# A change to a kernel

A Trainium2 kernel in Tile. Each change is traced through the code before it is run; then its result is given, and at the end why.

## The inputs

From the reference program:

~~~python
D_MODEL = 1024
BATCH = 1
SEQ = 1024
DEPTH = 2
GRID_W = 64
CTX_LEN = 256
N_GROUPS = 4
GROUP_HEADS = 4
GROUP_WIDTH = D_MODEL // N_GROUPS
HEAD_DIM = GROUP_WIDTH // GROUP_HEADS
D_MIX = N_GROUPS * GROUP_WIDTH
A_KV_HEADS = 2
B_KV_HEADS = 2
Q_BLOCK = 128
WINDOW = 128
WIN_BLOCK = 128
MLSTM_CHUNK = 64
NA_KH = 8
NA_KW = 16
D_FF = ((8 * D_MODEL // 3 + 127) // 128) * 128
CONV_W = 3
ROPE_THETA = 10000.0
EPS = 1e-6
NEG_INF = -1e30
SPLIT_SIZES = (GROUP_WIDTH, A_KV_HEADS * HEAD_DIM, A_KV_HEADS * HEAD_DIM,
               GROUP_WIDTH, B_KV_HEADS * HEAD_DIM, B_KV_HEADS * HEAD_DIM,
               GROUP_WIDTH, GROUP_WIDTH, GROUP_WIDTH, GROUP_WIDTH, 4 * GROUP_HEADS,
               GROUP_WIDTH, GROUP_WIDTH, GROUP_WIDTH)
D_IN = sum(SPLIT_SIZES)
kernel_name = 'hybrid_parallel_heads_dit_block'
_drawn_inputs = setup_inputs
def setup_inputs(seed: int = 0) -> dict:
    key = jax.random.key(seed)
    ks = jax.random.split(key, 24)
    nrm = jax.random.normal
    f32 = jnp.float32
    gate_noise = 0.1 * nrm(ks[10], (DEPTH, 4, GROUP_HEADS), f32)
    forget_bias = jnp.linspace(3.0, 6.0, GROUP_HEADS, dtype=f32)
    gate_bias = gate_noise + jnp.array([0.0, 1.0, 0.0, 1.0], f32)[None, :, None] * forget_bias[None, None, :]
    return {
        'x': nrm(ks[0], (BATCH, SEQ, D_MODEL), f32),
        'c': nrm(ks[1], (BATCH, D_MODEL), f32),
        'ctx': nrm(ks[2], (BATCH, CTX_LEN, D_MODEL), f32),
        'c_ctx': nrm(ks[3], (D_MODEL,), f32),
        'w_mod': nrm(ks[4], (DEPTH, D_MODEL, 6 * D_MODEL), f32) * (0.5 * D_MODEL ** -0.5),
        'b_mod': 0.02 * nrm(ks[5], (DEPTH, 6 * D_MODEL), f32),
        'g_norm1': 1.0 + 0.05 * nrm(ks[6], (DEPTH, D_MODEL), f32),
        'g_norm2': 1.0 + 0.05 * nrm(ks[7], (DEPTH, D_MODEL), f32),
        'w_in': nrm(ks[8], (DEPTH, D_MODEL, D_IN), f32) * D_MODEL ** -0.5,
        'a_q_gain': 1.0 + 0.05 * nrm(ks[9], (DEPTH, HEAD_DIM), f32),
        'a_k_gain': 1.0 + 0.05 * nrm(ks[11], (DEPTH, HEAD_DIM), f32),
        'b_sink': 0.5 * nrm(ks[12], (DEPTH, GROUP_HEADS), f32),
        'c_gate_bias': gate_bias.reshape(DEPTH, 4 * GROUP_HEADS),
        'd_rel_bias': 0.2 * nrm(ks[13], (DEPTH, GROUP_HEADS, 2 * NA_KH - 1, 2 * NA_KW - 1), f32),
        'g_group': 1.0 + 0.05 * nrm(ks[14], (DEPTH, D_MIX), f32),
        'w_out': nrm(ks[15], (DEPTH, D_MIX, D_MODEL), f32) * D_MIX ** -0.5,
        'w_up': nrm(ks[16], (DEPTH, D_MODEL, 2 * D_FF), f32) * D_MODEL ** -0.5,
        'conv_w': nrm(ks[17], (DEPTH, CONV_W, 2 * D_FF), f32) * CONV_W ** -0.5,
        'conv_b': 0.02 * nrm(ks[18], (DEPTH, 2 * D_FF), f32),
        'w_down': nrm(ks[19], (DEPTH, D_FF, D_MODEL), f32) * D_FF ** -0.5,
        'g_final': 1.0 + 0.05 * nrm(ks[20], (D_MODEL,), f32),
    }
def setup_inputs(seed=0):
    import zlib
    import numpy as np
    out = dict(_drawn_inputs(seed))
    spreads = {}
    factors = {'a_q_gain': 8.0, 'a_k_gain': 8.0, 'b_sink': 8.0, 'd_rel_bias': 4.971, 'conv_b': 5.552}
    for name, (base, spread) in spreads.items():
        noise = np.random.default_rng([zlib.crc32(name.encode()), seed]).standard_normal(out[name].shape)
        drawn = base * np.exp(spread * noise) if base else spread * noise
        out[name] = __import__('jax').numpy.asarray(drawn.astype(out[name].dtype))
    for name, factor in factors.items():
        out[name] = (out[name] * factor).astype(out[name].dtype)
    return out
~~~

## The kernel

This version passes the check below. Parts that the changes do not touch are left out, as marked.

~~~python
from contextlib import ExitStack
import numpy as np
import concourse.bass as bass
import concourse.tile as tile
from concourse import mybir
F32 = mybir.dt.float32
F32R = mybir.dt.float32r
BF16 = mybir.dt.bfloat16
AF = mybir.ActivationFunctionType
ALU = mybir.AluOpType
PSUM = bass.MemoryType.PSUM
AX = mybir.AxisListType
P = 128
D = 1024
KD = 8
NCTX = 256
NLAT = 1024
NTOK = NCTX + NLAT
NT = NTOK // P
HD = 64
# ... lines 21 to 28 left out
C_A = ("a", 0, 512)
# ... lines 30 to 33 left out
class Net:
# ... lines 35 to 38 left out
    def sb(self, stack, name, bufs=1, side=None):
        return stack.enter_context(self.tc.tile_pool(name=name, bufs=bufs, side=side, reuse_waits="tile"))
    def ps(self, stack, name, bufs=1, side=None):
        return stack.enter_context(self.tc.tile_pool(name=name, bufs=bufs, space=PSUM, side=side, reuse_waits="tile"))
    def split(self, hi, lo, src):
        nc = self.nc
        nc.scalar.copy(out=hi, in_=src)
        nc.vector.tensor_tensor(out=lo, in0=src, in1=f32v(hi), op=ALU.subtract)
    def weight(self, pool, src, eng, bufs, tag, raws=2, w=512):
        nc = self.nc
        raw = pool.tile([P, 512], F32, tag="raw", name="raw", bufs=raws)
        dst = raw[:, 0:w]
        if len(src.shape) == 3:
            dst = dst.rearrange("p (k f) -> p k f", k=src.shape[1])
# ... lines 53 to 55 left out
        nc.scalar.copy(out=hi[:, 0:w], in_=raw[:, 0:w])
# ... lines 57 to 65 left out
    def build(self):
        nc, a = self.nc, self.a
        with ExitStack() as st:
# ... lines 69 to 81 left out
            self.stat = c.tile([P, KD, 32], F32, name="stat")
# ... lines 83 to 94 left out
        self.sD_qk = tc.dram_tile([NT, P, 8, 2, HD], F32, name="sD_qk")
        self.sD_v = tc.dram_tile([NT, P, 256], F32, name="sD_v")
# ... lines 97 to 99 left out
    def cond_vector(self, st):
        nc, a = self.nc, self.a
        p = self.sb(st, "cv")
        pp = self.ps(st, "cvp")
        row = p.tile([16, P], F32, name="crow")
# ... lines 105 to 113 left out
        for l in range(2):
# ... lines 115 to 118 left out
            self.bm.append(self.const.tile([P, 48], F32, name=f"bm{l}"))
            nc.vector.tensor_copy(self.bm[l], tb)
        nc.vector.scalar_tensor_tensor(
            out=self.stat[:, :, 0:2].rearrange("p k v -> p v k"),
            in0=th.rearrange("p (v k) -> p v k", v=2), scalar=1.0,
            in1=h.rearrange("p (v k) -> p v k", v=2), op0=ALU.add, op1=ALU.mult)
    def vectors(self, l, st, pp, tag):
        nc, a = self.nc, self.a
        vp = self.vecp
        p = self.sb(st, f"vrow{l}")
        r1 = p.tile([112, P], F32, name="r1")
        r2 = p.tile([96, P], F32, name="r2")
        cw = a["conv_w"]
        nc.sync.dma_start(r1[0:24], a["gvec"][l])
        nc.sync.dma_start(r1[24:68], cw[l, 0].rearrange("(k p) -> k p", p=P))
        nc.sync.dma_start(r1[68:112], cw[l, 1].rearrange("(k p) -> k p", p=P))
        nc.sync.dma_start(r2[0:44], cw[l, 2].rearrange("(k p) -> k p", p=P))
        nc.sync.dma_start(r2[44:88], a["conv_b"][l].rearrange("(k p) -> k p", p=P))
        nc.sync.dma_start(r2[88:96], a["g_final"].rearrange("(k p) -> k p", p=P))
        t = pp.tile([P, 512], F32, tag=tag, name="vt")
# ... lines 139 to 141 left out
        nc.vector.tensor_copy(v, t[:, 0:208])
        for o in (24, 68, 112, 156):
            nc.vector.tensor_scalar(v[:, o + 22:o + 44], v[:, o + 22:o + 44], 0.5, None, ALU.mult)
        self.v = v
        self.g1, self.g2 = v[:, 0:8], v[:, 8:16]
        self.cw = [v[:, 24:68], v[:, 68:112], v[:, 112:156]]
        self.cb = v[:, 156:200]
        self.gf = v[:, 200:208]
# ... lines 150 to 166 stand in the diff
            nc.tensor.matmul(o[:, 8 * b:8 * b + 8], row[:, b * P:(b + 1) * P], self.sel8, start=True, stop=True)
        bm = self.bm[l][:, sec * 16:(sec + 1) * 16].rearrange("p (g b) -> p b g", b=4)
        for v in range(2):
            nc.vector.tensor_tensor(out=modT[:, sec * 16:(sec + 1) * 16, v].rearrange("p (g b) -> p b g", b=4),
                                    in0=o[:, 0:32].rearrange("p (b g v) -> p b g v", b=4, v=2)[:, :, :, v], in1=bm, op=ALU.add)
        yield 0.3
    def rstd_rows(self, xs, n, p, pp, tag):
        nc = self.nc
        nb = n // P
        acc = pp.tile([P, 512], F32, tag=tag + "a", name="ssq")
        for b in range(4):
            sq = p.tile([P, 2, n], F32, tag="nsq", name="nsq", bufs=2)
            nc.scalar.activation(out=sq, in_=xs[:, 2 * b:2 * b + 2], func=AF.Square)
            for j in range(2):
                k = 2 * b + j
                g = 32 * (k % 4)
                nc.tensor.matmul(acc[g:g + 32, 0:n], self.ones[:, 0:32], sq[:, j], start=(k < 4), stop=(k >= 4),
                                 skip_group_check=True)
        row = p.tile([P, n], F32, tag="nrow", name="nrow", bufs=2)
        nc.scalar.copy(out=row, in_=acc[:, 0:n])
        ss = pp.tile([P, 512], F32, tag=tag + "a", name="ss")
        for i in range(nb):
            nc.tensor.matmul(ss[:, i:i + 1], row[:, i * P:(i + 1) * P], self.mean, start=True, stop=True)
# ... lines 190 to 194 left out
    def normed(self, xs, n, t, p, pp, tag):
        nc = self.nc
        nb = n // P
        rs = self.rstd_rows(xs, n, p, pp, tag)
        bc = pp.tile([P, 512], F32, tag=tag, name="rsbc")
        dg = p.tile([P, nb, P], F32, tag="ndg", name="ndg", bufs=2)
        for i in range(nb):
            nc.vector.tensor_scalar(dg[:, i], self.ident, rs[:, i:i + 1], None, ALU.mult)
        nc.tensor.matmul(bc[:, 0:n], self.ones, dg.rearrange("p a b -> p (a b)"), start=True, stop=True)
        nc.vector.tensor_tensor(out=t, in0=xs, in1=bc[:, 0:n].unsqueeze(1).broadcast_to([P, KD, n]), op=ALU.mult)
    def modulated(self, t, outs, scale, bias):
        nc = self.nc
        for k in range(KD):
            if k % 2:
                nc.scalar.activation(out=t[:, k], in_=t[:, k], func=AF.Identity, scale=scale[:, k:k + 1], bias=bias[:, k:k + 1])
            else:
                nc.vector.tensor_scalar(t[:, k], t[:, k], scale[:, k:k + 1], bias[:, k:k + 1], ALU.mult, ALU.add)
        for cols, hi, lo in outs:
            self.split(hi, lo, t[:, :, cols])
    def layer(self, l):
        nc, a, tc = self.nc, self.a, self.tc
        need_ctx = l < 1
        self.l, self.need_ctx = l, need_ctx
# ... lines 218 to 230 stand in the diff
        self.phase3(l, modT)
    def open_x(self):
        self.xst = ExitStack()
        self.xp = self.sb(self.xst, "xT", side="right")
        self.xT = self.xp.tile([P, KD, NTOK], F32, tag="xT", name="xT")
    def load_x(self, i, p, pp, tag):
        nc, a = self.nc, self.a
        xi = p.tile([P, D], F32, tag="xi", name="xi")
        nc.sync.dma_start(xi, a["ctx"][0, i * P:(i + 1) * P] if i < 2 else a["x"][0, (i - 2) * P:(i - 1) * P])
        for g in range(2):
            t = pp.tile([P, 512], F32, tag=tag, name="xt")
# ... lines 242 to 244 left out
            dst = self.xT[:, 4 * g:4 * g + 4, i * P:(i + 1) * P]
            src4 = t.rearrange("p (k t) -> p k t", k=4)
            if g:
                nc.scalar.copy(out=dst, in_=src4)
            else:
                nc.vector.tensor_copy(dst, src4)
    def phase1(self, l, modT, dst):
        with ExitStack() as st:
            hp = self.sb(st, f"hT{l}")
            wp = self.sb(st, f"win{l}")
            self.p1c = self.sb(st, f"p1k{l}")
            pm = self.ps(st, f"p1m{l}", bufs=2)
            self.hT = [(hp.tile([P, KD, P], F32R, name=f"hh{i}"), hp.tile([P, KD, P], F32R, name=f"hl{i}")) for i in range(NT)]
            ep = self.sb(st, f"p1e{l}", bufs=2)
# ... lines 259 to 273 stand in the diff
            nrm = self.sb(s2, f"nrm{l}", bufs=1)
            np_ = self.ps(s2, f"nps{l}", bufs=2)
            if l == 0:
                mp = self.sb(s2, f"wmod{l}", bufs=6)
                mod = self.mod_section(l, 0, mp, pm, "mm", modT)
                xp = self.sb(s2, "xin")
            self.vectors(l, s2, pm, "mm")
            def first(i0):
                if l == 0:
                    for i in range(i0, i0 + 2):
                        self.load_x(i, xp, np_, "lx")
                xs = self.xT[:, :, i0 * P:(i0 + 2) * P]
                nc.sync.dma_start(self.sX[:, :, i0 * P:(i0 + 2) * P], xs)
                self.normed(xs, 256, xs, nrm, np_, "n")
            if l == 0:
                first(0)
                for _ in mod:
                    pass
            for i0 in range(0, NT, 2):
                if l > 0 or i0 > 0:
                    first(i0)
                if i0 == 0:
                    W = self.proj_weights(l, C_A, wp)
                    self.gains(l, self.p1c)
                    self.gates = self.p1c.tile([P, 2, NT, 8], F32, name="gates")
                    scale1 = self.vecp.tile([P, KD, 2], F32, tag="sc1", name="sc1")
                    nc.vector.scalar_tensor_tensor(out=scale1, in0=modT[:, 8:16, :], scalar=1.0,
                                                   in1=self.g1.unsqueeze(2).broadcast_to([P, KD, 2]),
                                                   op0=ALU.add, op1=ALU.mult)
                    sc = scale1.rearrange("p k v -> p v k")
                    sh = modT[:, 0:8, :].rearrange("p k v -> p v k")
                v = 1 if i0 < 2 else 0
                self.modulated(self.xT[:, :, i0 * P:(i0 + 2) * P],
                               [(slice((i - i0) * P, (i - i0 + 1) * P), *self.hT[i]) for i in (i0, i0 + 1)],
                               sc[:, v], sh[:, v])
                for _ in self.proj_tiles(l, C_A, W, (i0, i0 + 1), pm, ep):
                    pass
    def gains(self, l, c):
        nc, a = self.nc, self.a
        self.cos = c.tile([P, 8, HD], F32, name="cos")
        self.sin = c.tile([P, 8, HD], F32, name="sin")
        nc.sync.dma_start(self.cos, a["cos"])
        nc.sync.dma_start(self.sin, a["sin"])
        g = c.tile([P, 6, HD], F32, name="gain6")
        for h in range(6):
            src = a["a_q_gain"] if h < 4 else a["a_k_gain"]
            nc.sync.dma_start(g[:, h, :], src[l:l + 1, :].broadcast_to([P, HD]))
        nc.vector.tensor_scalar(g[:, 0:4], g[:, 0:4], 0.125, None, ALU.mult)
        self.gain6 = g
        self.gbias = c.tile([P, 16], F32, name="gbias")
        nc.sync.dma_start(self.gbias, a["c_gate_bias"][l:l + 1, :].broadcast_to([P, 16]))
    def proj_fill(self, l, chunks, wp, pm, ep):
        self.done = set()
        for c in chunks:
            yield from self.proj_tiles(l, c, self.proj_weights(l, c, wp), range(NT), pm, ep)
            self.done.add(c[0])
    def proj_weights(self, l, chunk, wp):
        nc, a = self.nc, self.a
        name, c0, w = chunk
        W = []
        for k in range(KD):
            hi, lo = self.weight(wp, a["w_in"][l, k * P:(k + 1) * P, c0:c0 + w], nc.gpsimd, 8, "w", w=w)
            W.append((hi, lo))
        return W
    def proj_tiles(self, l, chunk, W, tiles, pm, ep):
        name, c0, w = chunk
        need_ctx = self.need_ctx
        for i in tiles:
            x0, x1 = 0, w
            if i < 2 and not need_ctx:
                x0, x1 = {"a": (256, 512), "b": (256, 512), "c1": (256, 512), "c2": (0, 256)}.get(name, (0, w))
            ps = pm.tile([P, 512], F32, tag="mm", name="pj")
            hi, lo = self.hT[i]
            for k in range(KD):
                wh, wl = (w[:, x0:x1] for w in W[k])
                self.mm3(ps[:, x0:x1], [((hi[:, k], lo[:, k]), (wh, wl))], k == 0, k == KD - 1)
                yield 3 * max(x1 - x0, 256) * 0.42e-3
            getattr(self, "out_" + name)(i, ps, ep, i >= 2 or need_ctx)
    def rope(self, i, src, ep):
        nc = self.nc
        t = ep.tile([P, 6, HD], F32, tag="rt", name="rt")
        sv = self.sin[:, i - 2].rearrange("p (a b c) -> p a b c", a=2, b=2)
        s4 = src.rearrange("p h (a b c) -> p h a b c", a=2, b=2)
        t4 = t.rearrange("p h (a b c) -> p h a b c", a=2, b=2)
        for h in range(2):
            for b in range(2):
                nc.gpsimd.tensor_tensor(t4[:, :, h, b], s4[:, :, h, 1 - b],
                                        sv[:, h, b].unsqueeze(1).broadcast_to([P, 6, 16]), ALU.mult)
        nc.gpsimd.tensor_tensor(src, src, self.cos[:, i - 2].unsqueeze(1).broadcast_to([P, 6, HD]), ALU.mult)
        nc.gpsimd.tensor_tensor(src, src, t, ALU.add)
    def store_qk(self, dram, i, t, h0):
        for d in range(2):
            self.nc.sync.dma_start(dram[i, :, h0:6, d, :], t[:, h0:6])
    def out_a(self, i, ps, ep, full):
        nc = self.nc
        h0 = 0 if full else 4
        n = 6 - h0
        src = ps[:, h0 * HD:384].rearrange("p (h d) -> p h d", d=HD)
        sq = ep.tile([P, 6, HD], F32, tag="rt", name="sq")
        nc.scalar.activation(out=sq[:, h0:6], in_=src, func=AF.Square)
        ss = ep.tile([P, 6], F32, tag="ss6", name="ss6")
        nc.vector.tensor_reduce(out=ss[:, h0:6], in_=sq[:, h0:6], axis=AX.X, op=ALU.add)
# ... lines 376 to 382 stand in the diff
            self.rope(i, q, ep)
        self.store_qk(self.sA_qk, i, q, h0)
        v = ep.tile([P, P], F32, tag="v", name="v")
        nc.scalar.copy(out=v, in_=ps[:, 384:512])
        nc.sync.dma_start(self.sA_v[i], v)
# ... lines 388 to 394 stand in the diff
        if i >= 2:
            self.rope(i, q, ep)
        self.store_qk(self.sB_qk, i, q, h0)
        v = ep.tile([P, P], F32, tag="v", name="v")
        nc.scalar.copy(out=v, in_=ps[:, 384:512])
        nc.sync.dma_start(self.sB_v[i], v)
    def out_e1(self, i, ps, ep, full):
        nc = self.nc
        back = 1 - i if i < 2 else 11 - i
        for d, s in ((0, i), (1, back)):
            nc.vector.tensor_tensor(out=self.gates[:, d, s, :], in0=ps[:, 8 * d:8 * d + 8],
                                    in1=self.gbias[:, 8 * d:8 * d + 8], op=ALU.add)
        e = ep.tile([P, 512], F32, tag="st", name="e5")[:, 0:320].rearrange("p (h d) -> p h d", d=HD)
        nc.scalar.mul(out=e[:, 0:4], in_=ps[:, 16:272].rearrange("p (h d) -> p h d", d=HD), mul=0.125)
        nc.vector.tensor_copy(e[:, 4], ps[:, 272:336])
        for d in range(2):
            nc.sync.dma_start(self.sD_qk[i, :, 0:5, d, :], e)
    def out_e2(self, i, ps, ep, full):
        nc = self.nc
        e = ep.tile([P, 512], F32, tag="st", name="e7")
        nc.scalar.copy(out=e[:, 0:192], in_=ps[:, 0:192])
        nc.vector.tensor_copy(e[:, 192:448], ps[:, 192:448])
        for d in range(2):
            nc.sync.dma_start(self.sD_qk[i, :, 5:8, d, :], e[:, 0:192].rearrange("p (h d) -> p h d", d=HD))
        nc.sync.dma_start(self.sD_v[i], e[:, 192:448])
    def out_c1(self, i, ps, ep, full):
        nc = self.nc
        e = ep.tile([P, 512], F32, tag="st", name="ec")
        if full:
            nc.scalar.mul(out=e[:, 0:256], in_=ps[:, 0:256], mul=0.125)
        nc.vector.tensor_copy(e[:, 256:512], ps[:, 256:512])
        x0 = 0 if full else 256
        nc.sync.dma_start(self.sC[i, :, x0:512], e[:, x0:512])
    def out_c2(self, i, ps, ep, full):
        nc = self.nc
        e = ep.tile([P, 512], F32, tag="st", name="ec")
        nc.vector.tensor_copy(e[:, 0:256], ps[:, 0:256])
        if full:
# ... lines 433 to 444 stand in the diff
        pp = self.ps(st, f"cps{l}", side="right")
        R = 42
        rows = ((0, 10), (32, 42))
        sel20 = cp.tile([R, 20], F32, tag="sel20", name="sel20")
        nc.sync.dma_start(sel20, a["sel20"])
        selr = cp.tile([106, 20], F32R, tag="selr", name="selr")
        selr0 = cp.tile([106, 20], F32, tag="selr0", name="selr0")
        nc.sync.dma_start(selr0, a["sel106"])
        nc.vector.tensor_copy(selr, selr0)
        mask = cp.tile([P, 2, P], F32, tag="cmask0", name="cmask0")
        nc.sync.dma_start(mask, a["cmask"])
        maskb = cp.tile([P, 2, P], BF16, tag="cmask", name="cmask")
        nc.vector.tensor_copy(maskb, mask)
        idb = cp.tile([P, P], BF16, tag="idb", name="idb")
        nc.vector.tensor_copy(idb, self.ident)
        scal = cp.tile([P, 4, 4, 20], F32, tag="scal", name="scal")
        decb = cp.tile([P, 4, 20], F32, tag="decb", name="decb")
        MM = cp.tile([106, 512], F32R, tag="MM", name="MM")
        with ExitStack() as s2:
            rp = self.sb(s2, f"crow{l}", side="right")
            X = rp.tile([R, 8, P], F32, name="X")
            nc.gpsimd.memset(X, 0.0)
            for d, (r0, r1) in enumerate(rows):
                for g in range(2):
                    t = pp.tile([P, 512], F32, tag="c", bufs=self.c_bufs, name="gt")
# ... lines 470 to 528 left out
            nc.vector.scalar_tensor_tensor(out=MM[64:106], in0=Mf, scalar=-1.0, in1=f32v(MM[0:R]),
                                           op0=ALU.mult, op1=ALU.subtract)
# ... lines 531 to 538 left out
            for (r0, r1), e_ in zip(rows, (P - 1, 0)):
                nc.vector.tensor_copy(Me[r0:r1], M[r0:r1, :, e_])
            wE = cm
            nc.vector.tensor_tensor(out=wE, in0=A, in1=Me.unsqueeze(2).broadcast_to([R, 4, P]), op=ALU.subtract)
# ... lines 543 to 547 left out
            nc.vector.tensor_tensor(out=d80, in0=sel20.unsqueeze(1).broadcast_to([R, 4, 20]),
                                    in1=dec.unsqueeze(2).broadcast_to([R, 4, 20]), op=ALU.mult)
            yield 9.0
            db = pp.tile([P, 512], F32, tag="c", bufs=self.c_bufs, name="db")
            nc.tensor.matmul(db[:, 0:80], self.ones[0:R, :], d80.rearrange("p a b -> p (a b)"), start=True, stop=True)
            nc.vector.tensor_copy(decb, db[:, 0:80].rearrange("p (a b) -> p a b", a=4))
            tk = pp.tile([P, 512], F32, tag="c", bufs=self.c_bufs, name="tk")
            for q, t in enumerate((A, wI, eN, wE)):
                for h in range(4):
# ... lines 557 to 569 stand in the diff
            for d in range(2):
                n = at[d][s]
                runs.append(self.mlstm_chunk(d, s, n, n >= 2 or need_ctx, s < at[1 - d].index(n),
                                             wk, pp, scal, decb, MM, selr, maskb, idb, C[d], hf))
        for r in runs[0:2]:
            next(r)
        for j in range(0, 2 * NT, 2):
            for r in runs[j + 2:j + 4]:
                next(r)
            live = runs[j:j + 2]
            while live:
                for r in list(live):
                    if next(r, 0) == 0:
                        live.remove(r)
                    else:
                        yield 1.0
    def mlstm_chunk(self, d, s, n, want, first, wk, pp, scal, decb, MM, selr, maskb, idb, C, hf):
        nc = self.nc
        r = 10 * d + s
        x = wk.tile([P, 512], F32, tag="cx", name="cx", bufs=4)
        va = wk.tile([P, 4, 65], F32, tag="va", name="va", bufs=4)
# ... lines 591 to 595 left out
        yield 1
# ... lines 597 to 652 left out
        if s < NT - 1:
            kw = wk.tile([P, 4, HD], F32, tag="kw", name="kw")
            nc.vector.tensor_tensor(out=kw, in0=k, in1=scal[:, 3, :, r].unsqueeze(2).broadcast_to([P, 4, HD]), op=ALU.mult)
            dc = pp.tile([P, 512], F32, tag="c", bufs=self.c_bufs, name="dc")
# ... lines 657 to 680 left out
    def load_kv(self, kp, side, name, qk_d, v_d, nkv, h0):
        nc = self.nc
        KS = [kp.tile([P, NTOK], F32R, name=f"ks{j}") for j in range(nkv)]
        VS = [kp.tile([P, NT, P], F32R, name=f"vs{j}") for j in range(nkv)]
        with ExitStack() as s2:
            lp = self.sb(s2, name + "ld", side=side)
            bv, bk = 10 // nkv, 8 // nkv
            for i0 in range(0, NT, bv):
                vt = lp.tile([P, bv, nkv, HD], F32, tag="vt", name="vt")
                nc.sync.dma_start(vt.rearrange("p n h d -> p n (h d)"), v_d[i0:i0 + bv].rearrange("n p c -> p n c"))
                for j in range(nkv):
                    self.split(VS[j][:, i0:i0 + bv, 0:64], VS[j][:, i0:i0 + bv, 64:128], vt[:, :, j])
            for i0 in range(0, NT, bk):
                n = min(bk, NT - i0)
                kt = lp.tile([P, bk, nkv, P], F32, tag="kt", name="kt")
                for i in range(n):
                    nc.sync.dma_start(kt[:, i].rearrange("p h d -> p (h d)"),
                                      qk_d[i0 + i, :, h0:h0 + nkv].rearrange("p h u d -> p (h u d)"))
                for j in range(nkv):
                    t = self.asp.tile([P, 4, P], F32, tag="T", name="kT", bufs=self.t_bufs).rearrange("p a b -> p (a b)")
                    for i in range(n):
                        nc.tensor.transpose(t[:, i * P:(i + 1) * P], kt[:, i, j], self.ident)
                    o = KS[j][:, i0 * P:(i0 + n) * P]
                    nc.scalar.copy(out=o, in_=t[:, 0:n * P])
                    nc.vector.tensor_tensor(out=o[64:128], in0=t[64:128, 0:n * P], in1=f32v(o[64:128]), op=ALU.subtract)
        return KS, VS
    def fetch_q(self, i, qk_d):
        qt = self.qp.tile([P, 4, P], F32, tag="qt", name="qt", bufs=self.qt_bufs)
# ... lines 709 to 712 left out
        t = self.asp.tile([P, 4, P], F32, tag="T", name="qT", bufs=self.t_bufs)
# ... lines 714 to 719 left out
    def run_jobs(self, jobs, us):
        with self.tc.manual_schedule(engines={mybir.EngineType.PE}):
            cur, twos, n = None, [], 0
            while n < len(jobs) or twos:
                if cur is None and n < len(jobs):
                    cur = jobs[n]["one"]()
                if cur is not None:
                    if next(cur, self) is self:
                        twos.append([jobs[n]["two"](), False])
                        cur, n = None, n + 1
                    else:
                        self.pump(us)
                for g in twos[:2]:
                    if g is not twos[0] and not twos[0][1]:
                        break
                    r = next(g[0], self)
                    if r is self:
                        twos.remove(g)
                        break
                    g[1] = g[1] or bool(r)
                    self.pump(us)
    def pump(self, us):
        self.owed += us
        while self.owed > 0:
            c = next(self.fill, None)
            if c is None:
                self.owed = 0.0
            else:
                self.owed -= c
# ... lines 749 to 756 stand in the diff
            S = self.asp.tile([P, 512], F32, tag="S", name="S", bufs=self.s_bufs)
            nc.tensor.matmul(S[:, 0:n], QH[:, h], K, start=True, stop=False)
            nc.tensor.matmul(S[:, 0:n], QL[:, h], K, start=False, stop=True)
            nc.vector.tensor_tensor_reduce(out=Pm[:, o:o + n], in0=S[:, 0:n], in1=self.zero.broadcast_to([P, n]) if bias is None else bias,
                                           scale=-1.0, scalar=init, op0=ALU.add, op1=ALU.min, accum_out=nm[:, c:c + 1])
            init = nm[:, c:c + 1]
            o += n
            if c == len(chunks) - 1:
                nc.scalar.activation(out=Pm[:, 0:o], in_=Pm[:, 0:o], func=AF.Exp, scale=-1.0, bias=init, accum_out=den)
                if after:
                    after(Pm, init)
            yield
        return Pm
    def weigh(self, rows, blocks, V, take):
        nc = self.nc
        yield
        groups = [[]]
        for b in blocks:
            cells = [(s, b) for s in range(2) if b in rows[s][1]]
            if len(groups[-1]) + len(cells) > 4:
                groups.append([])
# ... lines 778 to 780 left out
        def products(cells, hi, lo):
            nonlocal O
            if O is None:
                O = self.asp.tile([P, 256], F32, tag="O", name="O", bufs=1)
# ... lines 785 to 793 left out
        for cells in groups:
            n = len(cells)
            t = self.asp.tile([P, 4, P], F32, tag="T", name="pT", bufs=self.t_bufs)
            for c, (s, b) in enumerate(cells):
                Pm, col = rows[s]
# ... lines 799 to 802 left out
            late.append((cells, hi, lo))
            if len(late) > 1:
                products(*late.pop(0))
            yield cells is groups[-1]
        yield True
        products(*late.pop(0))
        take(O)
        yield True
    def finish_y(self, i, grp, Os, den, wp):
        nc = self.nc
        Y = self.asp.tile([P, 4, P], F32, tag="T", name="Y", bufs=self.t_bufs).rearrange("p a b -> p (a b)")[:, 0:256]
# ... lines 814 to 818 left out
        nc.vector.tensor_tensor(out=yu.rearrange("p (h d) -> p h d", d=HD), in0=Y.rearrange("p (h d) -> p h d", d=HD),
                                in1=rd.unsqueeze(2).broadcast_to([P, 4, HD]), op=ALU.mult)
        self.group_norm(yu, i, grp, wp)
        self.ready[grp].add(i)
    def attn_psum(self, st, name, side, s_bufs, t_bufs):
        self.asp = self.ps(st, name + "s", side=side)
        self.s_bufs, self.t_bufs = s_bufs, t_bufs
    def attn_pools(self, st, name, side, pt_bufs, q_bufs, qt_bufs):
        self.pt_bufs, self.qt_bufs = pt_bufs, qt_bufs
        self.qp = self.sb(st, name + "q", bufs=q_bufs, side=side)
# ... lines 829 to 844 stand in the diff
        mask = cp.tile([P, 384], F32, name="bmask")
        nc.sync.dma_start(mask, a["bmask"])
        sink = cp.tile([P, 4], F32, name="sink")
        nc.sync.dma_start(sink, a["b_sink"][l:l + 1, :].broadcast_to([P, 4]))
        nsink = cp.tile([P, 4], F32, name="nsink")
        nc.vector.tensor_scalar(nsink, sink, -1.0, None, ALU.mult)
        self.attn_psum(st, f"b{l}", None, 2, 2)
        self.attn_pools(st, f"b{l}", None, 3, 2, 1)
# ... lines 853 to 858 stand in the diff
        T = {i: {} for i in tiles}
        self.ready[grp] = set()
        def fetch(i):
            if i in T:
                T[i]["qt"] = self.fetch_q(i, qk_d)
        def prep(i):
            if i in T:
                T[i]["q"] = self.prep_q(T[i]["qt"])
        fetch(tiles[0])
        prep(tiles[0])
        return [self.job_ab(grp, i, kv, T[i], KS, VS, mask, sink, fetch, prep) for i in tiles for kv in range(2)]
    def job_ab(self, grp, i, kv, t, KS, VS, mask, sink, fetch, prep):
        nc = self.nc
        K = KS[kv]
# ... lines 873 to 881 left out
        elif loc:
            m0 = (loc[0] - (i - 1)) * P
            n = len(loc) * P
            chunks.append((K[:, loc[0] * P:loc[0] * P + n], mask[:, m0:m0 + n]))
        blocks = [0, 1] + loc
        col = {b: j * P for j, b in enumerate(blocks)}
        width = NTOK if grp == 0 else 640
        def one():
            if kv == 0:
                fetch(i + 1)
# ... lines 892 to 894 left out
            else:
                prep(i + 1)
            t["rows", kv] = []
            for hh in range(2):
                h = 2 * kv + hh
                def after(Pm, nm, h=h):
                    nc.scalar.activation(out=t["es"][:, h:h + 1], in_=sink[0][:, h:h + 1], func=AF.Exp, bias=nm)
                init = 3.0e38 if sink is None else sink[1][:, h:h + 1]
                Pm = yield from self.softmax_rows(chunks, (*t["q"], h), init, t["den"][:, h:h + 1], width, sink and after)
                t["rows", kv].append((Pm, col))
        def take(O):
            if kv == 0:
                t["Os"] = self.wp.tile([P, 4, P], F32, tag="Os", name="Os", bufs=1)
            nc.scalar.copy(out=t["Os"][:, 2 * kv:2 * kv + 2], in_=O.rearrange("p (s t) -> p s t", s=2))
        def two():
            yield from self.weigh(t["rows", kv], blocks, {b: VS[kv][:, b] for b in blocks}, take)
            if kv:
                den = t["den"]
                if sink:
                    nc.vector.tensor_tensor(out=den, in0=den, in1=t["es"], op=ALU.add)
# ... lines 915 to 942 stand in the diff
            def fetch(p):
                if p in T:
                    T[p]["qt"] = [self.fetch_q(i, self.sD_qk) for i in p]
            def prep(p):
                if p in T:
                    T[p]["q"] = [self.prep_q(qt) for qt in T[p]["qt"]]
# ... lines 949 to 960 stand in the diff
        nc.sync.dma_start(cmask, a["dcol"])
        nc.sync.dma_start(corner, a["dcorner"])
        nc.sync.dma_start(flip, a["flip"])
        rp = a["rpb_pad"]
        for h in range(4):
            pre = bp.tile([P, 14, HD], F32, tag="pre", name="pre")
            for rr in range(2):
                src = rp[l, h, 1 - rr:15 - rr, 0:HD]
# ... lines 969 to 981 stand in the diff
        info = []
        for i in pair:
            qi = i - 2
            if i < 2:
                info.append((0, 0, None))
            elif 2 <= qi <= 5:
                info.append((2 * qi - 4, 9, EI[h]))
            else:
                r0 = 0 if qi < 2 else 8
                j0 = r0 - 2 * qi + 6
                info.append((r0, 8, EP[h][:, j0:j0 + 8]))
        cols = []
        for r0, nr, _ in info:
            c = {0: 0, 1: P}
            c.update({2 + r0 // 2 + j: NCTX + j * P for j in range((nr + 1) // 2)})
            cols.append(c)
        both = sorted(set(cols[0]) & set(cols[1]))
        blocks = both + sorted(set(cols[0]) - set(cols[1])) + sorted(set(cols[1]) - set(cols[0]))
        def one():
# ... lines 1001 to 1003 left out
            if h == 1:
                fetch((pair[0] + 2, pair[0] + 3))
            if h == 3:
                prep((pair[0] + 2, pair[0] + 3))
            t["rows", h] = []
            for s in range(2):
# ... lines 1010 to 1020 left out
                Pm = yield from self.softmax_rows(chunks, (*t["q"][s], h), 3.0e38, t["den", s][:, h:h + 1], 896, after)
# ... lines 1022 to 1036 left out
        self.nrm = self.sb(self.p3[0], f"n2{l}", side="right")
        self.p3s = self.sb(self.p3[1], f"p3{l}", side="right")
        self.p3p = self.ps(self.p3[1], f"p3m{l}", side="right")
# ... lines 1040 to 1067 left out
    def out_span(self, l, modT, span):
        nc, a = self.nc, self.a
        rp, pm = self.p3s, self.p3p
        t0, t1, v, _ = span
# ... lines 1072 to 1087 left out
        for f in range(KD):
            W = []
# ... lines 1090 to 1102 left out
    def norm2(self, l, modT, span, hp, nrm, np_):
        nc = self.nc
        t0, t1, v, _ = span
# ... lines 1106 to 1115 left out
    def mlp(self, l, modT, spans, H, st):
        nc, a = self.nc, self.a
        T = sum(t1 - t0 for t0, t1, _, _ in spans)
# ... lines 1119 to 1124 left out
        def up_tile(j):
            W = []
# ... lines 1127 to 1156 left out
        def down(js, G, spans_first):
            W = {(x, j): self.weight(wp, a["w_down"][l, j * P:(j + 1) * P, x * 512:(x + 1) * 512], nc.vector, 4, "wd", 3)
# ... lines 1159 to 1175 left out
    def final(self):
        nc, a = self.nc, self.a
        with ExitStack() as st:
            p = self.sb(st, "fin", bufs=4)
            pp = self.ps(st, "finp", bufs=2)
            for i in range(2, NT):
# ... lines 1182 to 1186 left out
                for g in range(2):
                    ps = pp.tile([P, 512], F32, tag="ft", name="ftp")
# ... lines 1189 to 1261 left out
~~~

## The check

Each version is built for the chip and then run in the instruction-level simulator with its race detector on. The run must end, and the outputs must be finite and agree with the reference within bounds. A version can fail by a data race, a semaphore race, a deadlock, NaN or inf, wrong values, a read of memory that it has not written, or a refusal by the build. The simulator fills memory that was never written with NaN and refuses most reads of bytes that still belong to an earlier tile. Tile gives a tile its slot at its first write; tiles of one tag take their slots in the order in which the code first writes them, while other ready work may be reordered; a deadlock over slots is found when the kernel is built.

## Change 1, to the kernel above

~~~diff
--- before.py
+++ after.py
@@ -150,17 +150,23 @@
     def mod_section(self, l, sec, pool, pp, tag, modT):
         nc, a = self.nc, self.a
         acc = pp.tile([P, 512], F32, tag=tag, name="modps")
+        def load(k):
+            W = []
+            for g in range(4):
+                W.append(pool.tile([P, 512], F32, tag="wmod", name="wmod"))
+                c0 = sec * 2048 + g * 512
+                nc.sync.dma_start(W[g], a["w_mod"][l, k * P:(k + 1) * P, c0:c0 + 512])
+            return W
+        W = load(0)
         for k in range(KD):
+            yield 1.0
             for g in range(4):
-                w = pool.tile([P, 512], F32, tag="wmod", name="wmod")
-                c0 = sec * 2048 + g * 512
-                nc.sync.dma_start(w, a["w_mod"][l, k * P:(k + 1) * P, c0:c0 + 512])
-                nc.tensor.matmul(acc[32 * g:32 * g + 32, :], self.stat[:, k, :], w,
+                nc.tensor.matmul(acc[32 * g:32 * g + 32, :], self.stat[:, k, :], W[g],
                                  start=(k == 0), stop=(k == KD - 1), skip_group_check=True)
-                yield 0.3
+            if k < KD - 1:
+                W = load(k + 1)
         row = pool.tile([P, 512], F32, tag="wmod", name="modrow")
         nc.scalar.copy(out=row, in_=acc)
-        yield 0.3
         yield 0.3
         o = pp.tile([P, 512], F32, tag=tag, name="modo")
         for b in range(4):
@@ -218,13 +224,14 @@
         self.fill, self.owed, self.gg, self.ready, self.projected = iter(()), 0.0, {}, {}, set()
         modT = self.vecp.tile([P, 48, 2], F32, tag="modT", name="modT") if l == 0 else self.modT_next
         if l == 0:
+            self.modT_next = self.vecp.tile([P, 48, 2], F32, tag="modT", name="modT")
             self.open_x()
             self.sel8 = self.const.tile([P, 8], F32, name="sel8")
             nc.sync.dma_start(self.sel8, a["sel8"])
         with ExitStack() as bst:
             with ExitStack() as dst:
-                D = self.phase1(l, modT, dst)
-                self.attn_d(l, modT, bst, *D)
+                E = self.phase1(l, modT, dst)
+                self.attn_d(l, bst, dst, *E)
             self.open_x()
             nc.sync.dma_start(self.xT, self.sX)
             self.attn_b(l, modT, bst)
@@ -259,15 +266,19 @@
             self.norm1(l, modT, wp, pm, ep)
             self.xst.close()
             self.fill = self.proj_fill(l, (C_E1, C_C1, C_C2, C_E2, C_B), wp, pm, ep)
-            self.attn_a(l, "right")
-            while "c2" not in self.done:
-                next(self.fill)
-            with ExitStack() as cst:
-                self.mlstm(l, cst)
-            D = self.prep_d(l, dst)
+            self.attn_a(l, "right", modT)
+            self.ml = self.mlstm_steps(l, dst)
+            with self.tc.manual_schedule(engines={mybir.EngineType.PE}):
+                while "e1" not in self.done:
+                    next(self.fill)
+                for us in self.ml:
+                    if us is None:
+                        break
+                    self.pump(us)
+                E = self.bias_d(l, dst)
             for _ in self.fill:
                 pass
-        return D
+        return E
     def norm1(self, l, modT, wp, pm, ep):
         nc = self.nc
         with ExitStack() as s2:
@@ -376,7 +387,7 @@
         nc.vector.tensor_scalar(ss[:, h0:6], ss[:, h0:6], 1.0 / HD, EPS, ALU.mult, ALU.add)
         rs = ep.tile([P, 6], F32, tag="rs6", name="rs6")
         nc.gpsimd.tensor_tensor(rs[:, h0:6], ss[:, h0:6], self.mhalf[:, h0:6], ALU.pow)
-        q = ep.tile([P, 6, HD], F32, tag="q6", name="q6")
+        q = ep.tile([P, 512], F32, tag="st", name="q6")[:, 0:384].rearrange("p (h d) -> p h d", d=HD)
         nc.vector.tensor_tensor(out=q[:, h0:6], in0=src, in1=rs[:, h0:6].unsqueeze(2).broadcast_to([P, n, HD]), op=ALU.mult)
         nc.vector.tensor_tensor(out=q[:, h0:6], in0=q[:, h0:6], in1=self.gain6[:, h0:6], op=ALU.mult)
         if i >= 2:
@@ -388,7 +399,7 @@
     def out_b(self, i, ps, ep, full):
         nc = self.nc
         h0 = 0 if full else 4
-        q = ep.tile([P, 6, HD], F32, tag="q6", name="q6")
+        q = ep.tile([P, 512], F32, tag="st", name="q6")[:, 0:384].rearrange("p (h d) -> p h d", d=HD)
         if full:
             nc.scalar.mul(out=q[:, 0:4], in_=ps[:, 0:256].rearrange("p (h d) -> p h d", d=HD), mul=0.125)
         nc.vector.tensor_copy(q[:, 4:6], ps[:, 256:384].rearrange("p (h d) -> p h d", d=HD))
@@ -433,12 +444,8 @@
             nc.scalar.activation(out=e[:, 256:512], in_=ps[:, 256:512], func=AF.Tanh, scale=0.5)
         x1 = 512 if full else 256
         nc.sync.dma_start(self.sC[i, :, 512:512 + x1], e[:, 0:x1])
-    def mlstm(self, l, st):
-        with self.tc.manual_schedule(engines={mybir.EngineType.PE}):
-            for us in self.mlstm_steps(l, st):
-                self.pump(us)
     def mlstm_steps(self, l, st):
-        self.c_bufs = 6
+        self.c_bufs = 3
         nc, a = self.nc, self.a
         need_ctx = self.need_ctx
         cp = self.sb(st, f"c{l}", side="right")
@@ -557,13 +564,14 @@
                     o = (q * 4 + h) * 20
                     nc.tensor.matmul(tk[:, o:o + 20], t[:, h, :], sel20, start=True, stop=True)
             nc.vector.tensor_copy(scal, tk[:, 0:320].rearrange("p (a b c) -> p a b c", a=4, b=4))
-        wk = self.sb(st, f"cw{l}", bufs=2, side="right")
         hf = cp.tile([P, NT, 4, HD], F32, tag="hf", name="hf")
         C = []
         for d in range(2):
             t = cp.tile([P, 2, 130], F32, tag=f"C{d}", name=f"C{d}")
             nc.gpsimd.memset(t, 0.0)
             C.append(t)
+        yield None
+        wk = self.sb(st, f"cw{l}", bufs=2)
         at = [list(range(NT)), [1, 0] + list(range(NT - 1, 1, -1))]
         runs = []
         for s in range(NT):
@@ -749,8 +757,8 @@
     def softmax_rows(self, chunks, q, init, den, width, after=None):
         nc = self.nc
         QH, QL, h = q
-        Pm = self.ap_.tile([P, width], F32, tag="Pm", name="Pm", bufs=4)
-        nm = self.ap_.tile([P, 4], F32, tag="nm", name="nm", bufs=4)
+        Pm = self.ap_.tile([P, width], F32, tag="Pm", name="Pm", bufs=self.pm_bufs)
+        nm = self.ap_.tile([P, 4], F32, tag="nm", name="nm", bufs=self.pm_bufs)
         o = 0
         for c, (K, bias) in enumerate(chunks):
             n = K.shape[1]
@@ -829,16 +837,33 @@
         self.wp = self.sb(st, name + "w", bufs=2, side=side)
         self.ii = self.wp.tile([P, HD], F32, name="ii", bufs=1)
         self.nc.sync.dma_start(self.ii, self.a["ii"])
-    def attn_a(self, l, side):
+    def attn_a(self, l, side, modT):
         with ExitStack() as st:
+            secs = ((0, 1, modT), (0, 2, modT), (1, 0, self.modT_next)) if l == 0 else ((1, 1, modT), (1, 2, modT))
+            mp = self.sb(st, f"wmods{l}", bufs=4, side=side)
+            mps = self.ps(st, f"wmodp{l}", side=side)
+            mods = (x for lm, sec, t in secs for x in self.mod_section(lm, sec, mp, mps, "mod", t))
+            dense, self.fill = self.fill, None
+            def both():
+                n = 0
+                for c in dense:
+                    n += 1
+                    if n % 10 == 0:
+                        next(mods, None)
+                    yield c
+            self.fill = both()
             kp = self.sb(st, f"akv{l}", side=side)
-            self.attn_psum(st, f"a{l}", side, 2, 3)
+            self.attn_psum(st, f"a{l}", side, 2, 2)
             self.attn_pools(st, f"a{l}", side, 3, 2, 1)
             KS, VS = self.load_kv(kp, side, f"a{l}", self.sA_qk, self.sA_v, 2, 4)
             self.ap_ = self.sb(st, f"ap{l}", side=side)
             jobs = self.jobs_ab(0, KS, VS, self.sA_qk, None, None)
             self.pump(15.0)
+            self.pm_bufs = 3
             self.run_jobs(jobs, 0.4)
+            for _ in mods:
+                pass
+            self.fill = dense
     def attn_b(self, l, modT, st):
         nc, a = self.nc, self.a
         cp = self.sb(st, f"bc{l}")
@@ -853,6 +878,7 @@
         self.ap_ = self.sb(st, f"bp{l}")
         self.open_phase3(l)
         self.fill = self.p3_fill(l, modT)
+        self.pm_bufs = 4
         self.run_jobs(self.jobs_ab(1, *self.kvB, self.sB_qk, mask, (sink, nsink)), 0.4)
     def jobs_ab(self, grp, KS, VS, qk_d, mask, sink):
         tiles = range(0 if self.need_ctx else 2, NT)
@@ -915,28 +941,16 @@
                 self.finish_y(i, grp, [t["Os"][:, h] for h in range(4)], den, self.wp)
                 yield True
         return dict(one=one, two=two)
-    def prep_d(self, l, dst):
-        self.attn_psum(dst, f"d{l}", "right", 2, 3)
-        kp = self.sb(dst, f"dkv{l}", side="right")
-        cp = self.sb(dst, f"dc{l}", side="right")
-        EP = [cp.tile([P, 14, HD], F32, name=f"ep{h}") for h in range(4)]
-        EI = [cp.tile([P, 9, HD], F32, name=f"ei{h}") for h in range(4)]
-        with ExitStack() as s2:
-            self.bias_d(l, s2, EP, EI)
-        return (EP, EI, *self.load_kv(kp, "right", f"d{l}", self.sD_qk, self.sD_v, 4, 4))
-    def attn_d(self, l, modT, bst, EP, EI, KS, VS):
+    def attn_d(self, l, bst, dst, EP, EI):
         kb = self.sb(bst, f"bkv{l}")
         with ExitStack() as st:
-            mp = self.sb(st, f"wmods{l}", bufs=4)
-            mps = self.ps(st, f"wmodp{l}")
-            if l == 0:
-                self.modT_next = self.vecp.tile([P, 48, 2], F32, tag="modT", name="modT")
-                secs = ((0, 1, modT), (0, 2, modT), (1, 0, self.modT_next))
-            else:
-                secs = ((1, 1, modT), (1, 2, modT))
-            self.attn_pools(st, f"d{l}", None, 4, 4, 4)
+            next(self.ml)
+            self.attn_psum(st, f"d{l}", None, 2, 2)
+            kp = self.sb(st, f"dkv{l}")
+            KS, VS = self.load_kv(kp, None, f"d{l}", self.sD_qk, self.sD_v, 4, 4)
+            self.attn_pools(st, f"d{l}", None, 4, 4, 2)
             self.ap_ = self.sb(st, f"dp{l}")
-            self.fill = (x for lm, sec, t in secs for x in self.mod_section(lm, sec, mp, mps, "mod", t))
+            self.fill = self.ml
             pairs = ([(0, 1)] if self.need_ctx else []) + [(i, i + 1) for i in range(2, NT, 2)]
             T = {p: {} for p in pairs}
             self.ready[3] = set()
@@ -949,12 +963,19 @@
             fetch(pairs[0])
             prep(pairs[0])
             self.kvB = self.load_kv(kb, None, f"b{l}", self.sB_qk, self.sB_v, 2, 4)
-            self.run_jobs([self.job_d(p, h, T[p], KS, VS, EP, EI, fetch, prep) for p in pairs for h in range(4)], 0.15)
-            for _ in self.fill:
-                pass
-    def bias_d(self, l, st, EP, EI):
+            self.pm_bufs = 4
+            self.run_jobs([self.job_d(p, h, T[p], KS, VS, EP, EI, fetch, prep) for p in pairs for h in range(4)], 0.5)
+            with self.tc.manual_schedule(engines={mybir.EngineType.PE}):
+                for _ in self.fill:
+                    pass
+    def bias_d(self, l, dst):
         nc, a = self.nc, self.a
+        cp = self.sb(dst, f"dc{l}", side="right")
+        EP = [cp.tile([P, 14, HD], F32, name=f"ep{h}") for h in range(4)]
+        EI = [cp.tile([P, 9, HD], F32, name=f"ei{h}") for h in range(4)]
+        st = ExitStack()
         bp = self.sb(st, f"db{l}", side="right")
+        pp = self.ps(st, f"dbp{l}", bufs=2, side="right")
         cmask = bp.tile([P, HD], F32, name="cmask", bufs=1)
         corner = bp.tile([P, 2, HD], F32, name="corner", bufs=1)
         flip = bp.tile([P, P], F32, name="flip", bufs=1)
@@ -969,13 +990,16 @@
                 src = bass.AP(tensor=src.tensor, offset=src.offset, ap=[[1, HD]] + [list(x) for x in src.ap])
                 nc.sync.dma_start(pre[64 * rr:64 * rr + 64], src)
             for b in range(2):
-                S = self.asp.tile([P, 512], F32, tag="S", name="S", bufs=self.s_bufs)
+                S = pp.tile([P, 512], F32, tag="S", name="S")
+                self.pump(2.0)
                 nc.tensor.matmul(S[:, 0:448], flip, pre[:, 7 * b:7 * b + 7].rearrange("p a b -> p (a b)"), start=True, stop=True)
                 nc.vector.tensor_tensor(out=EP[h][:, 7 * b:7 * b + 7], in0=S[:, 0:448].rearrange("p (a b) -> p a b", b=HD),
                                         in1=cmask.unsqueeze(1).broadcast_to([P, 7, HD]), op=ALU.add)
             nc.gpsimd.tensor_copy(EI[h], EP[h][:, 2:11])
             for b, s in ((0, 0), (1, 8)):
                 nc.gpsimd.tensor_tensor(EI[h][:, s], EI[h][:, s], corner[:, b], ALU.add)
+        st.close()
+        return EP, EI
     def job_d(self, pair, h, t, KS, VS, EP, EI, fetch, prep):
         nc = self.nc
         K = KS[h]
~~~

### Trace

1. Hunks, in the diff's order.
- `mod_section`: loads four `wmod` tiles ahead per `k`, yields before the matmuls, and has one late yield fewer.
- `layer`: `modT_next` is allocated early; new arguments.
- `phase1`: `attn_a` gets `modT`; `mlstm_steps` runs up to `yield None`, then `bias_d`, then the rest of the fill.
- `out_a`, `out_b`: `q` moves from tag `q6` to tag `st`.
- `mlstm_steps`: `c_bufs` 6 to 3; `wk` opens after `yield None`, on the left.
- `softmax_rows`: `Pm` and `nm` take `self.pm_bufs`.
- `attn_a`: modulation pools `wmods`/`wmodp`, a `both()` fill, T slots 3 to 2, `pm_bufs = 3`.
- `attn_b`: `pm_bufs = 4`.
- `prep_d` removed; `attn_d` loads its own K/V on the left and fills with `self.ml`.
- `bias_d`: own pool `dbp` and `pump(2.0)`.

2. `mod_section` with `bufs=4`. `load(0)` takes slots 0-3 and the k=0 matmuls read them. `load(1)` is written after those matmuls, and so on to k=7. `row` then takes one slot, and the next section's fourth load waits for `row`, whose readers (the `o` matmuls) are already issued. `acc` and `o` share one PSUM slot; `nc.scalar.copy(out=row, in_=acc)` ends `acc` before `o` is written. Program order satisfies every slot.

3. Does `modT_next` overwrite `modT`? The old code also held both under tag `modT`, and layer 1 allocates none. Sections 1 and 2 write columns 16-47, while norm1 reads `modT[:, 0:16]`. The writes are finished by `for _ in mods: pass` before phase 3 reads them. No fault here.

4. PSUM banks. `attn_a`: mm 2 + mod 1 + S 2 + T 2 + O 1 = 8. `phase1` after it: mm 2 + c 3 + dbp 2 = 7. `attn_d`: c 3 + S 2 + T 2 + O 1 = 8. The Trainium skill gives 8 banks per partition, so all three fit.

5. Pool nesting. Right: `c`, `cps`, then `crow` opens and closes, then `dc`, then `db`/`dbp` open and close. Left: `bkv`, then `cw` in `dst`, then the inner `st` pools. They close as `st`, `dst`, `bst`, which is last-in first-out on each side.

6. Does `both()` damage `dense`? Its `for` does not close the inner generator, and `self.fill = dense` restores it. `self.done` is reset once the fill starts in `self.pump(15.0)`, so layer 1 sees no stale "e1".

7. `pm_bufs = 3` in `attn_a`: can a third and fourth live `Pm` meet? Layer 1 is the clean case, since `tiles` starts at 2 and every tile has all keys. Width 1280 with S tiles of 512 columns needs at least three chunks a row. Lines 873 to 881 are left out, but no split gives fewer. With three chunks, `one()` has 6 yields and a seventh call that ends it, so a job takes 7 iterations of `run_jobs`. The ten blocks give two cells each, four to a group, hence five groups, and both rows are transposed in every group. `two()` steps: an initial yield, g1 to g5 (g5 yields True), one more True, then products and `take` with True, then the end for kv=0.

8. First job J0 ends `one` at iteration 7.
- Iteration 7: J0 initial yield.
- Iterations 8-12: J1 r0c0, r0c1, r0c2, r1c0, r1c1, each followed by J0 g1 to g5.
- Iteration 13: J1 r1c2, then J0's extra True.
- Iteration 14: J1 joins `twos`; J0 does `take`; J1 makes its initial yield because J0's flag is set.

Here J1's second `Pm` is first written at iteration 11 and needs J0's slot, last read by g5 at iteration 12. PE reaches J1 r1c2 only at 13. The S slots (2) let r1c0 and r1c1 be issued before g5, so the chain resolves. A two-slot T does not block g5 either: it needs g3's split, which precedes the vector write. This overlap is late but possible.

9. Next overlap, J1 `two` against J2 `one`.
- Iteration 15: PE issues J2 r0c0. In the `for`, J0 is exhausted: `twos.remove(g)` and `break`. J1 takes no step.
- Iteration 16: J2 r0c1, then J1 g1.
- Iteration 17: J2 r0c2, then g2.
- Iteration 18: J2 r1c0, then g3.
- Iteration 19: J2 r1c1, then g4.
- Iteration 20: J2 r1c2, then g5.

The current `one` is stepped before `twos`, so r1c2's matmul stands ahead of the g5 transposes in the PE order, which `manual_schedule(engines={mybir.EngineType.PE})` fixes.

10. Slots at iteration 18. The three `Pm` slots hold J1 row 0, J1 row 1 and J2 row 0. J2 row 1's first write is `tensor_tensor_reduce(out=Pm[:, o:o + n]...` for r1c0. It must wait until a J1 row is released, and both J1 rows are read by g5. J2 row 0 is live for its own later groups. The matching `nm` slots do not help.

11. S slots (2). r0c0 A, r0c1 B, r0c2 A, r1c0 B, r1c1 A, r1c2 B. r1c2's matmul needs B, which r1c0's reduce must read first. That gives a ring: S matmul r1c2 waits for the reduce of r1c0; the reduce waits for J1's `Pm`; that `Pm` waits for g5's transposes; g5 waits on PE behind the r1c2 matmul. Reordering the Vector queue cannot break it, because all the edges are slots, data and the fixed PE order. With four slots, J2 row 1 would take J0's second slot, free since iteration 12, so the earlier code had no such ring. More than three chunks would change the count of steps, but the natural 512-wide split gives three.

12. Layer 0 reaches the same steady pattern among latent tiles. Once each older `two` costs one skipped step, g5 falls at the sixth step of every following job. A finishing kv=1 job also costs exactly one skip: its `finish_y` step lets the next group run, and its exhaustion breaks the loop.

13. Remaining places. Whether `c_bufs = 3` holds two interleaved `mlstm_chunk` runs depends on lines 597 to 652, left out. In `bias_d`, S tiles are first written after `pump(2.0)`, with two banks free. `q` in the shared `st` tag is released by its own stores. SBUF totals cannot be formed from the printed lines.

14. Weighing. The ring over `Pm`, S and the PE order in `attn_a` is on every schedule and is closed by no line. Tile should find it as a slot deadlock when the kernel is built, before any value is computed. A space refusal is possible but unsupported. The forecast is a deadlock.

Verdict before the run: it deadlocks (chance of passing: 9 in 100).

### Result

The version deadlocked.

~~~text
DeadlockException: Deadlock detected!
Tile qt_2407 (needed by I-2408, InstDMACopy from kernel.py::717) is waiting for a slot of tag 'qt' (without tag= or offset=, a tile's tag is its name) of pool 'a0q' (bufs=1); all of that tag's slots are held by qt_2043.
Tile wmod_2059 (needed by I-2060, InstDMACopy from kernel.py::158) is waiting for a slot of tag 'wmod' (without tag= or offset=, a tile's tag is its name) of pool 'wmods0' (bufs=4); all of that tag's slots are held by wmod_1927, wmod_1929, wmod_1931, wmod_1933.
Tile Pm_1960 (needed by I-1965, InstCustomDveAnt from kernel.py::768) is waiting for a slot of tag 'Pm' (without tag= or offset=, a tile's tag is its name) of pool 'ap0' (bufs=3); all of that tag's slots are held by Pm_1754, Pm_1820, Pm_1892.
Tile S_2016 (needed by I-2017, InstMatmult from kernel.py::766) is waiting for a slot of tag 'S' (without tag= or offset=, a tile's tag is its name) of pool 'a0s' (bufs=2); all of that tag's slots are held by S_1962, S_1993.
Tile raw_2116 (needed by I-2117, InstDMACopy from kernel.py::53) is waiting for a slot of tag 'raw' (without tag= or offset=, a tile's tag is its name) of pool 'win0' (bufs=2); all of that tag's slots are held by raw_2104, raw_2110.
Tile whi_2106 (needed by I-2108, InstTensorCopy from kernel.py::56) is waiting for a slot of tag 'whi' (without tag= or offset=, a tile's tag is its name) of pool 'win0' (bufs=8); all of that tag's slots are held by whi_1318, whi_1324, whi_1330, whi_1336, whi_2082, whi_2088, whi_2094, whi_2100.
If the tiles on a line above must be live at the same time, raise bufs= for their tag or give some of them another tag.
  line 1282, in kernel: with tile.TileContext(nc, schedule_with_timeline_sim=True) as tc:
~~~

## Trying a fix

Steps 9 to 11 found it: Pm_1960 is J2 row 1, facing Pm_1754, Pm_1820 and Pm_1892; S_2016 is r1c2 behind S_1962 and S_1993. The trigger is `self.pm_bufs = 3`. g5 must precede r1c2; extra yields supply that without another 5 KiB slot.

~~~diff
--- before.py
+++ after.py
@@ -924,4 +924,6 @@
             for hh in range(2):
                 h = 2 * kv + hh
+                if grp == 0:
+                    yield
                 def after(Pm, nm, h=h):
                     nc.scalar.activation(out=t["es"][:, h:h + 1], in_=sink[0][:, h:h + 1], func=AF.Exp, bias=nm)
~~~

With two extra yields, r1c0 comes sixth in a job and g5 falls no later than that iteration. r1c1 and r1c2 then follow g5 on PE, so the `Pm` and S waits form no ring. The skips when an older job ends keep that order. No tile is added. The extra `pump` calls move fill work earlier. Unproved remains `c_bufs = 3`, which this deadlock may have hidden. Chance of passing: 64 in 100.

The patched version passed the check.

The run confirms that the order of the two extra yields passes with three `Pm` slots; the patched version was not run on a chip. The patch cures the fault. It delays a group A job's score matmuls against the older job's groups; neither yield was tested alone. "Pm_1960 is J2 row 1" is false: J2 is a kv=0 job of the layer 1 count, and the stuck row is a kv=1 job's in layer 0.

## Why change 1 failed

A slot frees only after its tile's last access, here the g5 transposes that read `Pm`. A reader can never free it when it stands, in the fixed PE order, behind an instruction that waits for that slot directly or through other waits. Here g5 stands behind the r1c2 matmul, which waits for a score slot that only the blocked reduce can give back. The rule comes from the code and the message. Before the change, `bufs=4` protected these lines: the second row took a slot of an older, finished job, so its first reduce could run and give back its score slot.

On a chip. The build stops while the instructions are being ordered, so no program exists and nothing reaches a chip.

The trace in hindsight. The forecast was right, and by the real cause. Steps 7 to 11 decided it and hold: the held set of step 10 and the S ring of step 11 are those of the message.

The counts of steps 7 to 9 are for layer 1; the message is from layer 0. There qt_2043, fetched after S_2016, shows that the stuck row belongs to a kv=1 job. If context tiles take one chunk and one group, which left-out lines decide, the same loop count stops in the kv=1 job of tile 2. Step 7's three chunks rested on left-out lines; the three S tiles agree with them. Step 13's doubt about `c_bufs = 3` could not show in the failing version; the patched version, which keeps it, passed.

To carry over. When a change lowers `bufs` of a tile shared by a softmax stage and a transpose stage under a fixed PE order, step the job loop past its first overlap, counting skipped steps. Check whether the old tile's last PE reader still stands before the new row's matmul that needs a recycled score slot.
